# A change to a kernel

A Trainium2 kernel in Tile. Each change is traced through the code before it is run; then its result is given, and at the end why.

## The inputs

From the reference program:

~~~python
D_MODEL = 1024
BATCH = 1
SEQ = 256
DEPTH = 2
HEAD_DIM = 64
ATTN_HEADS = 8
ATTN_WIDTH = ATTN_HEADS * HEAD_DIM
GLA_HEADS = 4
GLA_DK = 64
GLA_DV = 128
GLA_K_WIDTH = GLA_HEADS * GLA_DK
GLA_V_WIDTH = GLA_HEADS * GLA_DV
GLA_GATE_RANK = 16
GLA_TAU = 16.0
GLA_CHUNK = 64
MIX_WIDTH = ATTN_WIDTH + GLA_V_WIDTH
IN_WIDTH = 3 * ATTN_WIDTH + 2 * GLA_K_WIDTH + 2 * GLA_V_WIDTH + GLA_GATE_RANK
D_FF = -(-8 * D_MODEL // (3 * 256)) * 256
ROPE_THETA = 500000.0
ROPE_DIM = HEAD_DIM // 4
DILATED_PATTERNS = ((128, 1), (512, 4), (2048, 16))
N_PATTERNS = len(DILATED_PATTERNS)
N_KEYS = DILATED_PATTERNS[0][0] // DILATED_PATTERNS[0][1] + 1
Q_BLOCK = 128
RMS_EPS = 1e-6
F32 = jnp.float32
DEPTH_2 = 1
N_HEADS_FOX = 8
N_HEADS_MOBA = 8
FOX_WIDTH = N_HEADS_FOX * HEAD_DIM
MOBA_WIDTH = N_HEADS_MOBA * HEAD_DIM
MIX_WIDTH_2 = FOX_WIDTH + MOBA_WIDTH
IN_WIDTH_2 = 3 * FOX_WIDTH + 3 * MOBA_WIDTH + N_HEADS_FOX
MOBA_BLOCK = 256
MOBA_TOPK = 3
MOBA_Q_CHUNK = 64
TOP_K = 4
def setup_inputs(seed=0):
    out = dict(first_inputs(seed))
    for name, value in second_inputs(seed + 1).items():
        if name != "x":
            out[name + "_2"] = value
    return out
def setup_inputs(seed=0):
    import zlib
    import numpy as np
    out = dict(_drawn_inputs(seed))
    spreads = {}
    factors = {'b_ada_2': 4.525,
     'g_pre_mix_2': 6.004,
     'g_post_mix_2': 5.861,
     'b_forget_2': 8.0,
     'rel_bias_2': 3.91,
     'g_pre_ffn_2': 2.726,
     'g_post_ffn_2': 8.0,
     'b_router_2': 6.478,
     'b_gate_up_2': 8.0,
     'b_down_2': 52.876}
    for name, (base, spread) in spreads.items():
        noise = np.random.default_rng([zlib.crc32(name.encode()), seed]).standard_normal(out[name].shape)
        drawn = base * np.exp(spread * noise) if base else spread * noise
        out[name] = jnp.asarray(drawn.astype(out[name].dtype))
    for name, factor in factors.items():
        out[name] = (out[name] * factor).astype(out[name].dtype)
    return out
~~~

## The kernel

This version passes the check below. Parts that the changes do not touch are left out, as marked.

~~~python
import math
from contextlib import ExitStack, contextmanager
import numpy as np
import concourse.bass as bass
import concourse.tile as tile
from concourse import mybir
F32 = mybir.dt.float32
BF16 = mybir.dt.bfloat16
F32R = mybir.dt.float32r
I32 = mybir.dt.int32
U32 = mybir.dt.uint32
AF = mybir.ActivationFunctionType
# ... lines 13 to 16 left out
P = 128
T = 256
D = 1024
KC = D // P
DFF = 2816
NF = DFF // P
NE = 32
NEG = -1e30
EPS = 1e-6
LEVELS = (128, 64, 32, 16, 8, 4, 2)
AHEAD = 2
# ... lines 28 to 34 stand in the diff
NCST = C_CAU + T
C_IOTA = P
def constants():
    c = np.zeros((P, NCST), np.float32)
    p = np.arange(P)
    half = 8
    inv = (np.float32(500000.0) ** (-(np.arange(half, dtype=np.float32) * np.float32(2.0)) / np.float32(16))).astype(np.float32)
    for t in range(2):
        ang = (p + P * t).astype(np.float32)[:, None] * inv[None, :]
        c[:, C_ROPE + 16 * t: C_ROPE + 16 * t + 8] = np.cos(ang)
        c[:, C_ROPE + 16 * t + 8: C_ROPE + 16 * t + 16] = np.sin(ang)
    dist = P + p[:, None] - np.arange(T)[None, :]
    mult = ((dist >= 0) & (dist <= 128)).astype(np.int64)
# ... lines 48 to 58 left out
    for i, n in enumerate(LEVELS):
# ... lines 60 to 64 left out
        same = (u // n) == (t // n)
# ... lines 66 to 81 left out
def kernel_body(ctx, tc, I, out, stop=None, dbg=None):
    nc = tc.nc
    V, S, G, TE = nc.vector, nc.scalar, nc.gpsimd, nc.tensor
    cpool = ctx.enter_context(tc.tile_pool(name="cpool", bufs=1))
    xpool = ctx.enter_context(tc.tile_pool(name="xpool", bufs=1))
    spool = ctx.enter_context(tc.tile_pool(name="spool", bufs=4))
# ... lines 88 to 92 left out
    order = {}
    def nm(s):
        uid[0] += 1
        return f"{s}_{uid[0]}"
    def ps():
        return psum.tile([P, 512], F32, tag="ps", name=nm("ps"))
    def wtile():
        return ring.tile([P, 2048], F32, tag="w", name=nm("w"))
    def small(n, tag, dtype=F32, bufs=4):
        return spool.tile([P, n], dtype, tag=tag, name=nm(tag), bufs=bufs)
    h = cpool.tile([P, 2, D], F32, tag="h", name="h")
    nc.sync.dma_start(h[:, 0, :], I["x"][0:P, :])
    idio = cpool.tile([P, 2 * P], F32, name="idio")
    nc.scalar.dma_start(idio, I["idio"])
    ident = idio[:, :P]
    mhalf = cpool.tile([P, 4], F32, name="mhalf")
    G.memset(mhalf, -0.5)
# ... lines 110 to 116 stand in the diff
    lastd = dram.tile([1, D], F32, name="lastd")
    homed = dram.tile([2, P, D], F32, name="homed")
    cumd = dram.tile([8, T], F32, name="cumd")
    def rstd_from(ss, width):
        n = ss.shape[1]
        r = small(4, "rstd")
        G.tensor_scalar(out=r[:, :n], in0=ss, scalar1=1.0 / width, scalar2=EPS, op0=ALU.mult, op1=ALU.add)
        G.tensor_tensor(out=r[:, :n], in0=r[:, :n], in1=mhalf[:, :n], op=ALU.pow)
        return r
    def square_sum(src, dst, scale=1.0):
        S.activation(jpool.tile([P, 512], BF16, tag="junk", name=nm("junk"))[:, :src.shape[1]], src, AF.Square, scale=scale, accum_out=dst)
    def rstd_row(halves, junk=None):
        ss, r = small(2, "ss"), small(4, "rstd")
        for i, a in enumerate(halves):
            if junk is None:
                square_sum(a, ss[:, i:i + 1], 1.0 / 32.0)
            else:
                S.activation(junk(), a, AF.Square, scale=1.0 / 32.0, accum_out=ss[:, i:i + 1])
        G.tensor_scalar(out=r[:, :1], in0=ss[:, 0:1], scalar1=ss[:, 1:2], scalar2=EPS, op0=ALU.add, op1=ALU.add)
        G.tensor_tensor(out=r[:, :1], in0=r[:, :1], in1=mhalf[:, :1], op=ALU.pow)
        return r
    def gain(row, queue=nc.scalar):
        g = npool.tile([P, D], F32, tag="gain", name=nm("gain"), bufs=3)
# ... lines 140 to 143 left out
    def normed(t, gn, dst=None, shift=None):
        xn = dst if dst is not None else npool.tile([P, D], F32, tag="xn", name=nm("xn"), bufs=3)
        if shift is not None:
            for a, b, g in zip(halves(xn), halves(h[:, t, :]), halves(gn)):
                V.tensor_tensor(out=a, in0=b, in1=g, op=ALU.mult)
        if gn is first_gain:
            ss = small(1, "ss1")
            S.activation(npool.tile([P, D], BF16, tag="mod", name=nm("junk")), h[:, t, :], AF.Square, accum_out=ss)
            r = rstd_from(ss, D)
        else:
            r = rstd_row(halves(h[:, t, :]))
        for i, a in enumerate(halves(xn)):
            if shift is not None:
                V.scalar_tensor_tensor(a, a, r[:, 0:1], halves(shift)[i], ALU.mult, ALU.add)
            else:
                order[V] = V.scalar_tensor_tensor(a, halves(h[:, t, :])[i], r[:, 0:1], halves(gn)[i], ALU.mult, ALU.mult)
        return xn
    class Split:
        def __init__(self, hi, lo):
            self.hi, self.lo = hi, lo
        def h(self, kc, tok=slice(0, T)):
            return self.hi[kc // 4][:, kc % 4, tok]
        def l(self, kc, tok=slice(0, T)):
            return self.lo[kc // 4][:, kc % 4, tok]
        def fill(self, src, groups, tok):
            for i, g in enumerate(groups):
                q = ps()
                for j in range(4):
                    TE.transpose(q[:, j * P:(j + 1) * P], src[:, (4 * i + j) * P:(4 * i + j + 1) * P], ident)
                qv = q.rearrange("p (a b) -> p a b", a=4)
                hv = self.hi[g][:, :, tok]
                order[S] = S.copy(hv, qv)
                order[V] = V.tensor_tensor(out=self.lo[g][:, :, tok], in0=qv, in1=hv.bitcast(F32), op=ALU.subtract)
# ... lines 177 to 180 left out
    def post_norm(t, banks, gp):
        r = rstd_row(banks)
        mg = npool.tile([P, D], F32, tag="xn", name=nm("mg"), bufs=3)
        for a, b, g in zip(halves(mg), banks, halves(gp)):
            V.tensor_tensor(out=a, in0=b, in1=g, op=ALU.mult)
        for a, b in zip(halves(h[:, t, :]), halves(mg)):
            V.scalar_tensor_tensor(a, b, r[:, 0:1], a, ALU.mult, ALU.add)
    class Piece:
        def __init__(self, raw, store=None):
            self.raw, self.store, self.w = raw, store, None
        def split(self):
            if self.w is None:
                if self.store is not None:
# ... lines 194 to 206 left out
        TE.matmul(o, lhsT=ah, rhs=bh, start=first, stop=False)
        TE.matmul(o, lhsT=al, rhs=bh, start=False, stop=False)
        order[TE] = TE.matmul(o, lhsT=ah, rhs=bl, start=False, stop=last)
# ... lines 210 to 225 left out
    def mm_tok(o, x, piece, k0, nk, ks, t):
        wh, wl = piece.split()
        for k in range(2):
            kc = k0 + k
# ... lines 230 to 233 left out
        for kc in range(KC):
# ... lines 235 to 237 left out
        for _ in range(n):
# ... lines 239 to 247 left out
    class First:
# ... lines 249 to 252 left out
        def load(self, parts=1):
            self.pieces = [load_tok(w, c, 0, parts) + load_tok(w, c, 4, parts) for w, c in self.at]
# ... lines 255 to 266 left out
        def run(self, x, stores, late, done):
# ... lines 268 to 274 left out
            for t in range(2):
                o = [ps(), ps()]
                for b, pieces in zip(o, self.pieces):
                    for i, p in enumerate(pieces):
                        mm_tok(b, x, p, 2 * i, KC, (0, KC - 1), t)
                    if then is not None:
# ... lines 281 to 286 left out
    def gemm_feat(w, c0, x, evac, todo):
        for i in range(2):
            for j, p in enumerate(load_feat(w, c0 + 256 * i)):
# ... lines 290 to 293 left out
    class Out:
# ... lines 295 to 297 left out
        def load(self, g):
            return [(half, 4 * g + 2 * i, p) for half in range(2) for i, p in enumerate(load_tok(self.w, half * 512, 4 * g))]
        def front(self, x, todo):
            self.banks = [[ps(), ps()] for _ in range(2)]
            for half, k0, p in self.load(0):
# ... lines 303 to 305 left out
            self.back = self.load(1)
        def rear(self, x, t, ready=None):
            for i, (half, k0, p) in enumerate(self.back):
                mm_tok(self.banks[t][half], x, p, k0, KC, (0, KC - 1), t)
                if i == 1 and ready is not None:
                    ready()
    def attention(qT, kbd, v1, bias, dst):
        sa, sb, sc = [], [], []
        for u in range(4):
# ... lines 315 to 317 left out
            def scores(t=t, h0=h0, nk=nk, st=st):
                s = st["s"] = mix.tile([P, 4, T], F32, tag="s", name=nm("s"), bufs=2)
                for pr in range(2):
# ... lines 321 to 324 left out
                    V.tensor_tensor(out=s[:, 2 * pr:2 * pr + 2, :nk], in0=qv, in1=bias(t, h0 + 2 * pr, 2), op=ALU.add)
# ... lines 326 to 329 left out
                for j in range(4):
                    S.activation(s[:, j, :nk], s[:, j, :nk], AF.Exp, bias=nmx[:, j:j + 1])
            def transposes(t=t, st=st):
                s = st["s"]
                pT = st["pT"] = mix.tile([P, 2, 4, P], F32, tag="pT", name=nm("pT"), bufs=2)
                for kt in range(t + 1):
                    q = ps()
                    for j in range(4):
                        TE.transpose(q[:, j * P:(j + 1) * P], s[:, j, kt * P:(kt + 1) * P], ident)
                    (V.tensor_copy if kt else S.copy)(pT[:, kt].rearrange("p a b -> p (a b)"), q)
# ... lines 340 to 349 left out
            sa.append(scores)
            sb.append(transposes)
            sc.append(values)
        return sa, sb, sc
    def qk_transpose(src, t, dst, diag, scale):
        q = ps()
        for b in range(4):
            TE.transpose(q[:, b * P:(b + 1) * P], src[:, b * P:(b + 1) * P], ident)
        qv = q.rearrange("p (b k) -> p b k", b=4)
        if diag:
            for a in range(2):
                rows = slice(64 * a, 64 * a + 64)
                (V.tensor_copy if a else S.copy)(dst[rows, :, a, toks(t)], qv[rows])
        else:
            S.activation(dst[:, :, toks(t)], qv, AF.Copy, scale=scale)
# ... lines 365 to 372 stand in the diff
        V.tensor_tensor(out=v[:, :, 0, :], in0=a[:, :, 0, :], in1=b[:, :, 1, :], op=ALU.subtract)
        V.tensor_tensor(out=v[:, :, 1, :], in0=a[:, :, 1, :], in1=b[:, :, 0, :], op=ALU.add)
    def log_sigmoid(dst, z, shape, post):
        e = mix.tile(shape, F32, tag="pT", name=nm("lse"), bufs=2)
        V.scalar_tensor_tensor(e, z, -1.0, z, ALU.mult, ALU.min)
        S.activation(e, e, AF.Exp)
        S.activation(e, e, AF.Ln, bias=1.0)
        V.scalar_tensor_tensor(e, z, 0.0, e, ALU.min, ALU.subtract)
        V.tensor_scalar_mul(dst, e, post)
    ada = {"at": 0, "m": None}
    def ada_step():
# ... lines 384 to 394 left out
        for k in range(4):
            w, c = r[:, k * 512:(k + 1) * 512], cond[:, 4 * half + k:4 * half + k + 1]
            if half + k:
                V.scalar_tensor_tensor(m, w, c, m, ALU.mult, ALU.add)
            else:
                V.tensor_scalar(out=m, in0=w, scalar1=c, scalar2=None, op0=ALU.mult)
        if half:
# ... lines 402 to 405 left out
            if i == 5:
                q = ps()
                TE.transpose(q[0:24, :P], col, ident)
                V.tensor_tensor(out=row, in0=row, in1=q[0:24, :P], op=ALU.add)
                nc.scalar.dma_start(modd.rearrange("a (b f) -> (a b) f", f=P)[4 * g - 20:4 * g + 4], row)
    def mod_row(part, tag="xn", bufs=3):
        g = npool.tile([P, D], F32, tag=tag, name=nm("mod"), bufs=bufs)
        nc.scalar.dma_start(g, modd[part].partition_broadcast(P))
        return g
    def mixer1(lay, x, start, late, done, ready, gains):
        w = I["w_in"][lay]
        todo = []
        def tile_(shape, tag, bufs=1, dtype=F32):
            return mix.tile(shape, dtype, tag=tag, name=nm(tag), bufs=bufs)
        def f32r(tag, bufs=1, n=1024):
# ... lines 421 to 426 left out
        G.memset(kbd, 0.0)
        def rotated(o, t):
            a = tile_([P, 512], "s", 2)
            S.copy(a, o)
# ... lines 431 to 435 left out
        todo.append(start.run(x, [lambda: (f32r("big", 4), f32r("big", 4))] * 2 + [lambda: (f32r("pT", 2), f32r("pT", 2)), lambda: (f32r("A"), f32r("sr"))], late, first))
# ... lines 437 to 440 left out
        G.memset(v1[:, :, :, 64:65], 1.0)
        att = tile_([P, 2, 512], "att")
        def bias(t, h0, n):
            b = cst[:, C_DIL + (P if t == 0 else 0):C_DIL + T]
            return b.unsqueeze(1).to_broadcast([P, n, (t + 1) * P])
        sa, sb, sc = attention(qT, kbd, v1, bias, att)
        todo += [sa[0], sa[1]]
        o = gemm_tok(w, 1024, x, todo)
        for t in range(2):
            S.copy(v1[:, t, :, :64], o[t].rearrange("p (a d) -> p a d", a=8))
# ... lines 451 to 454 left out
        S.copy(lowT, low)
        G.memset(lowT[32:33, :], 1.0)
        G.memset(wg, 0.0)
# ... lines 458 to 460 left out
        gl = tile_([P, 2, T], "gl", 1, F32R)
# ... lines 462 to 590 left out
    def ffn1(lay, x, start, late, done, ready):
# ... lines 592 to 603 left out
        for b in range(2, NF // 2):
            ws = [load_feat(I[name][lay], b * 256) for name in ("w_gate", "w_up")]
# ... lines 606 to 641 left out
        order = list(range(NF - 4, NF)) + list(range(NF - 8, NF - 4))
# ... lines 643 to 649 left out
    with ExitStack() as cx:
# ... lines 651 to 654 left out
            return Split(two(xpool.tile([P, KC, T], F32R, tag="xh", name=nm("xh"))), two(xpool.tile([P, KC, T], F32R, tag="xl", name=nm("xl"))))
# ... lines 656 to 667 left out
        def early():
# ... lines 669 to 671 left out
            rb = mix.tile([P, 8], F32, tag="kx", name="rb", bufs=2)
# ... lines 673 to 699 left out
        for lay in range(2):
# ... lines 701 to 707 left out
            nxt = xT()
            done = finish(lambda g=g: g["post"], lambda g=g: g["pre"], None, nxt)
            with tc.tile_pool(name="mix", bufs=1, side="right", reuse_waits="tile") as mix:
# ... lines 711 to 724 left out
            nxt = xT()
            done = finish(lambda g=g: g["post"], lambda g=g: g["pre"], (lambda g=g: g["shift"]) if lay else None, nxt)
            with tc.tile_pool(name="ffn", bufs=1, side="right", reuse_waits="tile") as ffn:
# ... lines 728 to 731 left out
        def mixer2(x, start, late, done):
            w = I["w_in_2"]
            todo = []
            def tile_(shape, tag, bufs=1, dtype=F32):
                return mix.tile(shape, dtype, tag=tag, name=nm(tag), bufs=bufs)
# ... lines 737 to 787 left out
            ba, bb, bc = attention(qT_b, kbd_b, v1_b, bias_b, att[1])
# ... lines 789 to 806 left out
            def rear():
# ... lines 808 to 818 left out
                rest = done(1, end.banks[1])
# ... lines 820 to 842 left out
        def late_mix(late=late):
# ... lines 844 to 847 left out
            V.scalar_tensor_tensor(g["pre"], mod_row(4), 1.0, g["pre"], ALU.add, ALU.mult)
# ... lines 849 to 853 left out
            G.tensor_tensor(out=gf[:, 0:8], in0=gf[:, 0:8], in1=gf[:, 8:16], op=ALU.mult)
# ... lines 855 to 859 left out
        xm = xpool.tile([P, 2, D], F32, tag="xh", name="xm")
        xf = xpool.tile([P, KC, T], F32, tag="xl", name="xf")
        def shifted_bias():
            rc, q = g["router"], ps()
            for kc in range(KC):
                TE.matmul(q[:, :NE], lhsT=g["gf"][:, 16 + kc:17 + kc].to_broadcast([P, P]), rhs=rc[:, kc * NE:(kc + 1) * NE], start=kc == 0, stop=kc == KC - 1)
            b = rc[:, KC * NE:KC * NE + NE]
            V.tensor_tensor(out=b, in0=b, in1=q[:, :NE], op=ALU.add)
        def done(t, banks):
# ... lines 869 to 871 left out
            mg = npool.tile([P, D], F32, tag="xn", name=nm("mg"), bufs=3)
            ht, xt = halves(h[:, t, :]), halves(xm[:, t, :])
            for a, b, c in zip(halves(mg), banks, halves(g["post"])):
                order["mg"] = V.tensor_tensor(out=a, in0=b, in1=c, op=ALU.mult)
            def rest():
                for i, a in enumerate(halves(mg)):
                    V.scalar_tensor_tensor(ht[i], a, r[:, 0:1], ht[i], ALU.mult, ALU.add)
                    V.tensor_tensor(out=xt[i], in0=ht[i], in1=halves(g["pre"])[i], op=ALU.mult)
                g.setdefault("r", []).append(rstd_row(ht))
            return rest
        def columns(t):
            for c in range(0, KC, 4):
                q = ps()
                for j in range(4):
                    TE.transpose(q[:, j * P:(j + 1) * P], xm[:, t, (c + j) * P:(c + j + 1) * P], ident)
                S.copy(xf[:, c:c + 4, toks(t)], q.rearrange("p (a b) -> p a b", a=4))
        def rows(t):
            for a, b in zip(halves(xm[:, t, :]), halves(g["shift"])):
                V.scalar_tensor_tensor(a, a, g["r"][t][:, 0:1], b, ALU.mult, ALU.add)
        iot = idio[:, C_IOTA:C_IOTA + NE]
        def logits(t):
            if t == 0:
                rw = g["rw"] = npool.tile([P, 512], F32, tag="xn", name="rw", bufs=3)
                G.memset(rw[:, :P], 1.0)
                g["xt"] = [ps() for _ in range(2)]
                g["lg"] = []
            q = ps()
            for kc in range(KC):
                order[TE] = TE.matmul(q[:, :NE], lhsT=xf[:, kc, t * P:(t + 1) * P], rhs=g["router"][:, kc * NE:(kc + 1) * NE], start=kc == 0, stop=kc == KC - 1)
            g["lg"].append(q)
        def route(t):
            rw, q, br = g["rw"], g["lg"][t], g["router"][:, KC * NE:KC * NE + NE]
            sel, lg, ex = (rw[:, P + NE * (3 * t + i):P + NE * (3 * t + i + 1)] for i in range(3))
            V.scalar_tensor_tensor(lg, q[:, :NE], g["r"][t][:, 0:1], br, ALU.mult, ALU.add)
            top = spool.tile([P, 8], F32, tag="top", name=nm("top"), bufs=1)
            V.max(top, lg)
            ntop = spool.tile([P, 1], F32, tag="ntop", name=nm("ntop"), bufs=2)
            V.tensor_scalar_mul(ntop, top[:, 0:1], -1.0)
            eg = spool.tile([P, 4], F32, tag="eg", name=nm("eg"), bufs=1)
            se = spool.tile([P, 1], F32, tag="se", name=nm("se"), bufs=2)
            S.activation(eg, top[:, 0:4], AF.Exp, bias=ntop[:, 0:1], accum_out=se)
            S.activation(ex, lg, AF.Exp, bias=ntop[:, 0:1])
            ix = spool.tile([P, 8], U32, tag="ix", name=nm("ix"), bufs=1)
            V.max_index(ix, top, lg)
            ixf = spool.tile([P, 8], F32, tag="ixf", name=nm("ixf"), bufs=1)
            V.tensor_scalar_add(ixf, ix, 1.0)
            V.tensor_scalar(out=sel, in0=iot, scalar1=ixf[:, 0:1], scalar2=None, op0=ALU.is_equal)
            for j in range(1, 4):
                V.scalar_tensor_tensor(sel, iot, ixf[:, j:j + 1], sel, ALU.is_equal, ALU.add)
            g.setdefault("gates", []).append((ex, se, sel))
        def gates(t):
            ex, se, sel = g["gates"][t]
            V.reciprocal(se, se)
            V.scalar_tensor_tensor(gate[:, t, :], ex, se[:, 0:1], sel, ALU.mult, ALU.mult)
        def onehot(dst, slot0, pm, g=None):
            order[V] = V.tensor_scalar(out=dst, in0=idio[:, C_IOTA + slot0:C_IOTA + slot0 + dst.shape[1]], scalar1=pm, scalar2=g, op0=ALU.is_equal,
                            op1=ALU.bypass if g is None else ALU.mult)
# ... lines 929 to 939 stand in the diff
            ones = rw[:, :P]
            sel = [rw[:, P + 3 * NE * i:P + 3 * NE * i + NE] for i in range(2)]
            q = ps()
            if t:
                TE.matmul(q[:, :NE], lhsT=ones, rhs=sel[0], start=True, stop=False)
            TE.matmul(q[:, :NE], lhsT=tri, rhs=sel[t], start=t == 0, stop=True)
            V.scalar_tensor_tensor(posm[:, t, :], q[:, :NE], 1.0, sel[t], ALU.add, ALU.mult)
            if t:
                q = ps()
                for i in range(2):
                    TE.matmul(q[:, :NE], lhsT=ones, rhs=sel[i], start=i == 0, stop=i == 1)
                V.tensor_copy(cnt[:, :NE], q[:, :NE])
                V.tensor_reduce(out=cnt[:, NE:NE + 1], in_=q[:, :NE], axis=AX.X, op=ALU.max)
        mixb = cx.enter_context(tc.tile_pool(name="mixb", bufs=1))
        with tc.tile_pool(name="mix", bufs=1, side="right", reuse_waits="tile") as mix:
# ... lines 955 to 957 left out
        def etile():
            i = RING2[turn[0] % len(RING2)]
# ... lines 960 to 962 left out
            if i == HOME:
                return cpool.tile([P, 2048], F32, tag="h", name=nm("w2"))
            return (ring2 if i < 8 else ring3).tile([P, 2048], F32, tag=f"w{i}", name=nm("w2"))
        class Expert:
            def __init__(self, up, down, split=False, queue=nc.sync):
                self.up, self.down, self.ws, self.wd, self.split, self.queue = up, down, [], [], split, queue
            def load(self, n):
                for _ in range(n):
                    r = etile()
                    if len(self.ws) < KC:
                        self.queue.dma_start(r, self.up(len(self.ws)))
                        self.ws.append(r)
                    else:
                        k = len(self.wd)
                        if self.split and k == KC // 2 - 1:
                            for i in range(2):
                                self.queue.dma_start(r[:, i * D:(i + 1) * D], self.down(k).rearrange("(p k) f -> p k f", k=2)[:, i])
                        else:
                            self.queue.dma_start(r.rearrange("p (k f) -> p k f", k=2), self.down(k).rearrange("(p k) f -> p k f", k=2))
                        self.wd.append(r)
            def rest(self):
                self.load(KC + KC // 2 - len(self.ws) - len(self.wd))
        def expert(e):
            return Expert(lambda kc: I["w_gate_up"][e, kc * P:(kc + 1) * P, :], lambda b: I["w_down_2"][e, b * 256:(b + 1) * 256, :], e == NE - 1)
        first = expert(0)
        first.load(EARLY)
        rear()
        if stop == "mix2":
            return dump(h)
    with ExitStack() as cx:
        mo = cx.enter_context(tc.tile_pool(name="mo", bufs=2, reuse_waits="tile"))
        for t in range(2):
            nc.scalar.dma_start(homed[t], h[:, t, :])
        bb = mo.tile([P, 2, 512], F32R, name="bb", bufs=1)
        now = mo.tile([P, 6, NE], F32, name="now", bufs=1)
        qe = mo.tile([P, 2, NE], F32, name="qe", bufs=1)
# ... lines 999 to 1009 stand in the diff
            for kc in kcs:
                for b in range(2):
                    for a in range(2):
# ... lines 1013 to 1018 stand in the diff
            for b in range(2):
                TE.matmul(banks[b], lhsT=pick.rearrange("p a n -> p (a n)"), rhs=bb[:, b, :], start=False, stop=False)
# ... lines 1021 to 1033 stand in the diff
            for i in range(4):
                TE.transpose(q[:, i * P:(i + 1) * P], av[:, i // 2, i % 2, :], ident)
            aT = mo2.tile([P, 4, P], F32, tag="aT", name=nm("aT"), bufs=1)
            S.copy(aT.rearrange("p a b -> p (a b)"), q)
            qs = [ps(), ps()]
            at = [slice(64 * (b ^ j), 64 * (b ^ j) + 64) for b in range(2)]
            for f in range(KC):
                for b, q in enumerate(qs):
                    c0 = (f % 2) * D + b * 512
                    TE.matmul(q[at[b], :], lhsT=aT[:, f % 4, 64 * (f // 4):64 * (f // 4) + 64], rhs=wd[f // 2][:, c0:c0 + 512], start=f == 0, stop=f == KC - 1)
            for b, q in enumerate(qs):
                S.copy(y[0][at[b], b, :], q[at[b], :])
                V.tensor_tensor(out=y[1][at[b], b, :], in0=q[at[b], :], in1=y[0][at[b], b, :].bitcast(F32), op=ALU.subtract)
        def places():
# ... lines 1048 to 1054 stand in the diff
            return pT
# ... lines 1056 to 1062 stand in the diff
                    copy(gs[64 * i:64 * i + 64, j:j + 1], q[64 * j:64 * j + 64, j:j + 1])
            return gs
        def turned(pT, pg):
            n = pg.shape[2]
            q = ps()
            for t in range(2):
                TE.transpose(q[0:n, t * P:(t + 1) * P], pg[:, t, :], ident)
            S.copy(pT[0:n, :], q[0:n, :T])
        def sums(q, pT, y, t, b, first):
            for i in range(2):
                TE.matmul(q, lhsT=pT[:, b, toks(t)], rhs=y[i][:, b, :], start=first and i == 0, stop=i == 1)
        def combine(pT, y):
            for t in range(2):
                for b, a in enumerate(halves(acc[:, t, :])):
                    q = ps()
                    sums(q, pT, y, t, b, True)
                    V.tensor_tensor(out=a, in0=a, in1=q, op=ALU.add)
        def carry(banks, again=False):
            for t in range(2):
                for a, q in zip(halves(acc[:, t, :]), banks[t]):
                    if again:
                        TE.matmul(q, lhsT=ident, rhs=a, start=False, stop=True)
                    TE.matmul(q, lhsT=ident, rhs=a, start=True, stop=False)
        def extra_xt(slot0, pm):
            op = mo.tile([P, 2, 32], F32R, tag="opos", name=nm("opos"), bufs=1)
            for t in range(2):
                onehot(op[:, t, :], slot0, pm(t))
            xt = mo2.tile([P, KC, 32], F32, tag="aT", name=nm("oxt"), bufs=1)
            q = ps()
            for kc in range(KC):
                for t in range(2):
                    for i, part in enumerate((xmh, xml)):
                        TE.matmul(q[:, 32 * kc:32 * kc + 32], lhsT=part[:, t, kc * P:(kc + 1) * P], rhs=op[:, t, :], start=t + i == 0, stop=t + i == 2)
            S.copy(xt.rearrange("p k n -> p (k n)"), q[:, :KC * 32])
            return xt
        def extra_in(a, xt, sel, ws):
            banks = [ps()[:, :256] for _ in range(2)]
            for b in range(2):
                for i in range(4):
                    TE.matmul(banks[b][32 * i:32 * i + 32, :], lhsT=sel(i // 2).to_broadcast([P, 32]),
                              rhs=bb[:, b, 256 * (i % 2):256 * (i % 2) + 256].bitcast(F32), start=True, stop=False)
            for kc in range(KC):
                for b in range(2):
                    for i in range(4):
                        c0 = b * D + 256 * i
                        TE.matmul(banks[b][32 * i:32 * i + 32, :], lhsT=xt[:, kc, :], rhs=ws[kc][:, c0:c0 + 256], start=False, stop=kc == KC - 1)
            act(a, banks)
        def combine4(pT, y):
            for t in range(2):
                for i in range(4):
                    q, r, a = ps()[:, :256], slice(32 * i, 32 * i + 32), acc[:, t, 256 * i:256 * i + 256]
                    TE.matmul(q, lhsT=pT[r, toks(t)], rhs=y[r, :], start=True, stop=True)
# ... lines 1115 to 1122 stand in the diff
            q = ps()
            for j in range(2):
                TE.transpose(q[:, j * P:(j + 1) * P], a.rearrange("p (n k) -> p k n", k=2)[:, j, :], ident)
            aT = mo2.tile([P, 4, P], F32, tag="aT", name=nm("oaT"), bufs=1)
            aT, oy = aT[:, :2, :], aT[:, 2:, :].rearrange("p a b -> p (a b)")
            S.copy(aT.rearrange("p a b -> p (a b)"), q[:, :256])
            oT = mo2.tile([P, T], F32, tag="oT", name=nm("oT"), bufs=1)
            turned(oT, pg)
            q = ps()[:, :256]
            for f in range(KC):
                for i in range(4):
                    c0 = (f % 2) * D + 256 * i
# ... lines 1135 to 1160 stand in the diff
            with tc.If(most > P):
# ... lines 1162 to 1224 stand in the diff
                    ahead = places(), slot_gates(e + 1)
                if j == 0:
                    if last is not None:
                        combine(*last)
                    if e == NE // 2:
                        g4, bd = [mo.tile([P, 2, 512], F32, tag=tag, name=nm(tag), bufs=1) for tag in ("yh", "yl")]
                        g4, bd = g4[:, :, :P], bd[:, 0, :256]
                        gT = mo2.tile([P, T], F32, tag="oT", name="gT", bufs=1)
                        nc.scalar.dma_start(bd, I["b_down"])
                        for t in range(2):
                            G.tensor_copy(g4[:, t, :].rearrange("p (a b) -> p a b", a=4), copies4(gate[:, t, :]))
                        turned(gT, g4)
                        combine4(gT, bd)
                    y = [mo.tile([P, 2, 512], F32R, tag=tag, name=nm(tag), bufs=1) for tag in ("yh", "yl")]
                if e + 1 == NE:
                    fin = [[psum.tile([P, 512], F32, tag="g1", name=nm("fin")) for _ in range(2)] for _ in range(2)]
                    carry(fin)
            g2(a, w.wd, y, j)
            with tc.If(n > 64):
                extra_out(more[0], 64, pm, gt, w.wd)
                with tc.If(n > 96):
# ... lines 1246 to 1256 stand in the diff
        for t in range(2):
            for b, q in enumerate(fin[t]):
                sums(q, *last, t, b, False)
            r.append(rstd_row(fin[t], lambda: mo2.tile([P, 512], F32, tag="g", name=nm("junk"), bufs=1)))
            for a, q, g in zip(halves(acc[:, t, :]), fin[t], halves(gp2)):
                V.tensor_tensor(out=a, in0=q, in1=g, op=ALU.mult)
        for t in range(2):
            for a, b, o in zip(halves(acc[:, t, :]), halves(home[:, t, :]), halves(out[t * P:(t + 1) * P, :])):
                V.scalar_tensor_tensor(b, a, r[t][:, 0:1], b, ALU.mult, ALU.add)
                nc.sync.dma_start(o, b)
def quarters(b):
    return b.reshape(b.shape[0], 4, -1).transpose(1, 0, 2).reshape(4 * b.shape[0], -1)
def layout(inputs):
    a = {k: np.ascontiguousarray(v) for k, v in inputs.items()}
    return {
# ... lines 1272 to 1279 left out
        "w_gate_up": a["w_gate_up_2"][0], "b_gate_up": quarters(a["b_gate_up_2"][0]), "w_down_2": a["w_down_2"][0], "b_down": quarters(a["b_down_2"][0]),
    }
_OUTS = [((T, D), "float32")]
def kernel(**inputs):
# ... lines 1284 to 1291 left out
    out = nc.dram_tensor("out_0_dram", (T, D), F32, kind="ExternalOutput").ap()
# ... lines 1293 to 1296 left out
    return r.results[0]["out_0_dram"].reshape(1, T, D)
~~~

## The check

Each version is built for the chip and then run in the instruction-level simulator with its race detector on. The run must end, and the outputs must be finite and agree with the reference within bounds. A version can fail by a data race, a semaphore race, a deadlock, NaN or inf, wrong values, a read of memory that it has not written, or a refusal by the build. The simulator fills memory that was never written with NaN and refuses most reads of bytes that still belong to an earlier tile. Tile gives a tile its slot at its first write; tiles of one tag take their slots in the order in which the code first writes them, while other ready work may be reordered; a deadlock over slots is found when the kernel is built. The race detector takes semaphore waits and drains, with what follows from them, as order. Queue order serves between TensorE's matmuls and transposes, except in the row-tile case below; on another engine it does not order a compute instruction's write after an earlier compute instruction's read, whatever the distance. It also counts as data races, when nothing orders them, two engines on one PSUM bank and 32-partition quadrant, reads included; two matmuls from different row tiles of one tiling mode into one bank and quadrant; and two Pool instructions in which different Q7 cores both read or both write the same 16 partitions, the cores being counted from each operand's start partition. A wait on an engine's compute instruction covers its earlier compute instructions. Most reads of SBUF or PSUM bytes last written under another tensor's name are refused, padding included.

## Change 1, to the kernel above

~~~diff
--- before.py
+++ after.py
@@ -28,7 +28,6 @@
 HOME = 99
 RING2 = (-1, 0, 1, -1, 2, 3, 4, 5, 6, 7, -1, -1, 8, 9, 10, 11, 12, HOME)
 EARLY = 10
-MANY = 30
 C_ROPE = 0
 C_DIL = C_ROPE + 32
 C_CAU = C_DIL + T
@@ -110,7 +109,7 @@
     gate = cpool.tile([P, 2, NE], F32, name="gate")
     posm = cpool.tile([P, 2, NE], F32, name="posm")
     cnt = cpool.tile([P, NE + 1], I32, name="cnt")
-    pos = cpool.tile([P, 2, P], F32R, name="pos")
+    pos = cpool.tile([P, 2, 2 * P], F32R, name="pos")
     posf = pos.bitcast(F32)
     toep = dram.tile([P, 8, 384], F32, name="toep")
     modd = dram.tile([6, D], F32, name="modd")
@@ -365,8 +364,8 @@
     def rope(src, t):
         v = src.rearrange("p (a c) -> p a c", a=8)[:, :, :16].rearrange("p a (b c) -> p a b c", b=2)
         cs = cst[:, C_ROPE + 16 * t:C_ROPE + 16 * t + 16]
-        a = spool.tile([P, 8, 2, 8], F32, tag="ropea", name=nm("ra"), bufs=1)
-        b = spool.tile([P, 8, 2, 8], F32, tag="ropeb", name=nm("rb"), bufs=1)
+        a = mix.tile([P, 8, 2, 8], F32, tag="ropea", name=nm("ra"), bufs=1)
+        b = mix.tile([P, 8, 2, 8], F32, tag="ropeb", name=nm("rb"), bufs=1)
         ab = [P, 8, 2, 8]
         V.tensor_tensor(out=a, in0=v, in1=cs[:, 0:8].unsqueeze(1).unsqueeze(1).to_broadcast(ab), op=ALU.mult)
         V.tensor_tensor(out=b, in0=v, in1=cs[:, 8:16].unsqueeze(1).unsqueeze(1).to_broadcast(ab), op=ALU.mult)
@@ -929,11 +928,12 @@
         def spread(e, ts=(0, 1)):
             for j in range(2):
                 for t in ts:
-                    onehot(pos[:, t, 64 * j:64 * j + 64], 0, posm[:, t, e + j:e + j + 1])
+                    for i in range(2 if e else 1):
+                        onehot(pos[:, t, P * i + 64 * j:P * i + 64 * j + 64], 64 * i, posm[:, t, e + j:e + j + 1])
         def first_up(ts=(0, 1), kcs=range(KC)):
             for kc in kcs:
                 for t in ts:
-                    TE.matmul(g["xt"][kc // 4][:, P * (kc % 4):P * (kc % 4) + P], lhsT=xm[:, t, kc * P:(kc + 1) * P], rhs=posf[:, t, :],
+                    TE.matmul(g["xt"][kc // 4][:, P * (kc % 4):P * (kc % 4) + P], lhsT=xm[:, t, kc * P:(kc + 1) * P], rhs=posf[:, t, :P],
                               start=kc % 4 + t == 0, stop=kc % 4 + t == 4)
         def slots(t):
             rw, tri = g["rw"], g["router"][:, KC * NE + NE:]
@@ -999,11 +999,6 @@
         xmh = mo.tile([P, 2, D], F32R, name="xmh", bufs=1)
         xml = xpool.tile([P, 2, D], F32R, tag="xl", name="xml")
         mo2 = cx.enter_context(tc.tile_pool(name="mo2", bufs=2, reuse_waits="tile"))
-        ball = mo.tile([P, 2, 512], F32, tag="yh", name="ball", bufs=1)
-        for i in range(2):
-            nc.sync.dma_start(ball[64 * i:64 * i + 64], I["b_gate_up"].rearrange("(b r) f -> r b f", b=2))
-        S.copy(bb, ball)
-        V.tensor_sub(bb[64:], ball[64:], bb[64:].bitcast(F32))
         V.tensor_tensor(out=qe.rearrange("p a e -> p (a e)"), in0=ident[:, :64], in1=ident[:, 64:], op=ALU.add)
         ring3 = cx.enter_context(tc.tile_pool(name="ring3", bufs=1, reuse_waits="tile"))
         def g1(banks, xt, ws, kcs):
@@ -1013,6 +1008,12 @@
                         c0 = b * D + a * 512
                         order[TE] = TE.matmul(banks[b][64 * a:64 * a + 64, :], lhsT=xt[:, kc, :], rhs=ws[kc][:, c0:c0 + 512], start=kc == 0, stop=kc == KC - 1)
         ARMS = [mybir.EngineType.PE, mybir.EngineType.Activation, mybir.EngineType.DVE]
+        def load_bias():
+            ball = mo.tile([P, 2, 512], F32, tag="yh", name="ball", bufs=1)
+            for i in range(2):
+                nc.sync.dma_start(ball[64 * i:64 * i + 64], I["b_gate_up"].rearrange("(b r) f -> r b f", b=2))
+            S.copy(bb, ball)
+            V.tensor_sub(bb[64:], ball[64:], bb[64:].bitcast(F32))
         def bias(banks, e):
             pick = mo.tile([P, 2, 64], F32R, tag="pick", name=nm("pick"), bufs=1)
             order[G] = G.tensor_copy(pick, qe[:, :, e:e + 1].to_broadcast([P, 2, 64]))
@@ -1021,13 +1022,13 @@
         def act(a, banks, gs=None):
             gl, ln = banks
             V.tensor_scalar(out=a, in0=gl, scalar1=7.0, scalar2=None, op0=ALU.min)
-            S.activation(gl, a, AF.Sigmoid, scale=1.702)
+            order[S] = S.activation(gl, a, AF.Sigmoid, scale=1.702)
             V.tensor_scalar(out=ln, in0=ln, scalar1=7.0, scalar2=-7.0, op0=ALU.min, op1=ALU.max)
             if gs is None:
                 V.tensor_tensor(out=a, in0=a, in1=gl, op=ALU.mult)
             else:
                 V.scalar_tensor_tensor(a, a, gs, gl, ALU.mult, ALU.mult)
-            V.scalar_tensor_tensor(a, ln, 1.0, a, ALU.add, ALU.mult)
+            order[V] = V.scalar_tensor_tensor(a, ln, 1.0, a, ALU.add, ALU.mult)
         def g2(a, wd, y, j):
             q = ps()
             av = a.rearrange("p (b n k) -> p b k n", b=2, k=2)
@@ -1048,7 +1049,7 @@
             pT = mo2.tile([P, 2, T], F32R, tag="pT", name=nm("pT"), bufs=2)
             q = ps()
             for t in range(2):
-                TE.transpose(q[:, t * P:(t + 1) * P], posf[:, t, :], ident)
+                TE.transpose(q[:, t * P:(t + 1) * P], posf[:, t, :P], ident)
             S.copy(pT[:, 0, :], q[:, :T])
             S.copy(pT[0:64, 1, :], q[64:128, :T])
             V.tensor_copy(pT[64:128, 1, :], q[0:64, :T])
@@ -1056,7 +1057,7 @@
         def slot_gates(e):
             q = ps()
             for t in range(2):
-                TE.matmul(q[:, 0:2], lhsT=posf[:, t, :], rhs=gate[:, t, e:e + 2], start=t == 0, stop=t == 1)
+                TE.matmul(q[:, 0:2], lhsT=posf[:, t, :P], rhs=gate[:, t, e:e + 2], start=t == 0, stop=t == 1)
             gs = mo2.tile([P, 2], F32, tag="gs", name=nm("gs"), bufs=2)
             for j in range(2):
                 for i, copy in enumerate((S.copy, V.tensor_copy)):
@@ -1115,8 +1116,10 @@
                     V.tensor_tensor(out=a, in0=a, in1=q, op=ALU.add)
         def copies4(v):
             return v.unsqueeze(1).to_broadcast([P, 4, 32])
-        def extra_out(a, slot0, pm, gt, wd):
-            pg = mo2.tile([P, 512], F32, tag="g", name=nm("opg"), bufs=1)[:, :256].rearrange("p (a b) -> p a b", a=2)
+        def extra_out(a, slot0, pm, gt, wd, pg=None):
+            if pg is None:
+                pg = mo2.tile([P, 512], F32, tag="g", name=nm("opg"), bufs=1)[:, :256]
+            pg = pg.rearrange("p (a b) -> p a b", a=2)
             for t in range(2):
                 V.tensor_scalar(out=pg[:, t, :].rearrange("p (a b) -> p a b", a=4), in0=copies4(idio[:, C_IOTA + slot0:C_IOTA + slot0 + 32]),
                                 scalar1=pm(t), scalar2=gt(t), op0=ALU.is_equal, op1=ALU.mult)
@@ -1135,26 +1138,35 @@
                     TE.matmul(q[32 * i:32 * i + 32, :], lhsT=aT[:, f % 2, 32 * (f // 2):32 * (f // 2) + 32], rhs=wd[f // 2][:, c0:c0 + 256], start=f == 0, stop=f == KC - 1)
             S.copy(oy, q)
             combine4(oT, oy)
-        def gathered(banks):
-            xt = mo.tile([P, KC, P], F32, tag="xt", name=nm("xt"), bufs=1)
+        def pick_up(banks=None):
+            n = 2 if banks is None else 4
+            if banks is None:
+                banks = [ps() for _ in range(4)]
+                for kc in range(KC):
+                    for t in range(2):
+                        for i, part in enumerate((xmh, xml)):
+                            TE.matmul(banks[kc // 2][:, T * (kc % 2):T * (kc % 2) + T], lhsT=part[:, t, kc * P:(kc + 1) * P], rhs=pos[:, t, :],
+                                      start=kc % 2 + t + i == 0, stop=kc % 2 + t + i == 3)
+            x = mo.tile([P, KC, T], F32, tag="xt", name=nm("xt"), bufs=1)
             for i, q in enumerate(banks):
-                order.setdefault("up", []).append((V.tensor_copy if i % 2 else S.copy)(xt[:, 4 * i:4 * i + 4, :].rearrange("p a b -> p (a b)"), q))
-            return xt
-        def pick_up():
-            banks = [ps() for _ in range(2)]
-            for kc in range(KC):
-                for t in range(2):
-                    for i, part in enumerate((xmh, xml)):
-                        TE.matmul(banks[kc // 4][:, P * (kc % 4):P * (kc % 4) + P], lhsT=part[:, t, kc * P:(kc + 1) * P], rhs=pos[:, t, :],
-                                  start=kc % 4 + t + i == 0, stop=kc % 4 + t + i == 5)
-            return gathered(banks)
+                (V.tensor_copy if i % 2 else S.copy)(x[:, n * i:n * i + n, :512 // n], q.rearrange("p (a b) -> p a b", a=n))
+            return x
         def begin(e, w):
             banks = [psum.tile([P, 512], F32, tag="g1", name=nm("g1")) for _ in range(2)]
             xe = xt[:, :, 64 * (e % 2):64 * (e % 2) + 64]
             g1(banks, xe, w.ws, range(AHEAD))
-            bias(banks, e)
-            return w, banks, xe
-        def many():
+            if e:
+                bias(banks, e)
+            return w, banks, xe, xt[:, :, P + 64 * (e % 2):P + 64 * (e % 2) + 64]
+        def count(e):
+            ne = spool.tile([1, 1], I32, tag="ne", name=nm("ne"), bufs=2)
+            if e > 1:
+                with tc.issue_after(order[G].ins):
+                    G.tensor_copy(ne, cnt[0:1, e:e + 1])
+            else:
+                G.tensor_copy(ne, cnt[0:1, e:e + 1])
+            return nc.values_load(ne[0:1, 0:1], engines=ARMS, min_val=0, max_val=T)
+        def many(spare):
             cmax = spool.tile([1, 1], I32, tag="ne", name="cmax", bufs=2)
             V.tensor_copy(cmax, cnt[0:1, NE:NE + 1])
             most = nc.values_load(cmax[0:1, 0:1], min_val=0, max_val=T)
@@ -1162,63 +1174,69 @@
                 V.tensor_scalar_add(now[:, 0:2, :], posm, -128.0)
                 V.tensor_copy(now[:, 2:4, :], gate)
                 V.tensor_copy(now[:, 4:6, :], qe)
+                a1, pg = spare[:, :256], spare[:, 256:]
                 with tc.For_i(0, NE, 1) as ei:
                     w = Expert(lambda kc: I["w_gate_up"][bass.ds(ei, 1), kc * P:(kc + 1) * P, :].rearrange("o p f -> (o p) f"),
                                lambda b: I["w_down_2"][bass.ds(ei, 1), b * 256:(b + 1) * 256, :].rearrange("o p f -> (o p) f"))
                     w.rest()
                     for c in range(4):
-                        a1 = mo2.tile([P, 256], F32, tag="og", name=nm("og"), bufs=2)
                         extra_in(a1, extra_xt(32 * c, lambda t: now[:, t, 0:1]), lambda q: now[:, 4 + q, 0:1], w.ws)
-                        extra_out(a1, 32 * c, lambda t: now[:, t, 0:1], lambda t: now[:, 2 + t, 0:1], w.wd)
+                        extra_out(a1, 32 * c, lambda t: now[:, t, 0:1], lambda t: now[:, 2 + t, 0:1], w.wd, pg)
                     then = mo2.tile([P, T], F32, tag="oT", name="then", bufs=1)[:, :6 * NE].rearrange("p (a e) -> p a e", a=6)
                     V.tensor_copy(then[:, :, :NE - 1], now[:, :, 1:])
                     V.tensor_copy(now[:, :, :NE - 1], then[:, :, :NE - 1])
             turn[0] -= KC + KC // 2
-        xt = gathered(g["xt"])
+        xt = pick_up(g["xt"])
         dense.close()
         psum = ctx.enter_context(tc.tile_pool(name="psum2", bufs=4, space=PSUM))
         first.rest()
         nxt = begin(0, first)
         with tc.issue_after(order[TE].ins):
             ahead = places(), slot_gates(0)
-        with tc.issue_after(order["up"][0].ins), tc.issue_after(order["up"][1].ins):
-            for t in range(2):
-                S.copy(xmh[:, t, :], xm[:, t, :])
-                V.tensor_sub(xml[:, t, :], xm[:, t, :], xmh[:, t, :].bitcast(F32))
-        acc = xpool.tile([P, 2, D], F32, tag="xh", name="acc")
-        G.memset(acc, 0.0)
+        n = count(0)
         y = last = None
         for e in range(NE):
             j = e % 2
-            w, banks, xe = nxt
+            w, banks, xe, xs = nxt
             if j == 0:
                 pT, gs = ahead
             if j and e + 1 < NE:
                 spread(e + 1)
-            g1(banks, xe, w.ws, range(AHEAD, KC))
+            if e == 0:
+                load_bias()
+                g1(banks, xe, w.ws, range(AHEAD, KC - 1))
+                bias(banks, 0)
+            g1(banks, xe, w.ws, range(KC - 1 if e == 0 else AHEAD, KC))
             through = order[TE].ins
-            ne = spool.tile([1, 1], I32, tag="ne", name=nm("ne"), bufs=2)
-            with tc.issue_after(order[G].ins):
-                G.tensor_copy(ne, cnt[0:1, e:e + 1])
-            n = nc.values_load(ne[0:1, 0:1], engines=ARMS, min_val=0, max_val=T)
             if e + 1 < NE:
                 nw = expert(e + 1)
-                nw.load(len(RING2) - KC - KC // 2 if e + 1 == MANY else KC + KC // 2)
+                nw.rest()
             a = mo2.tile([P, 512], F32, tag="g", name=nm("g"), bufs=1)
             act(a, banks, gs[:, j:j + 1])
+            if e == 0:
+                with tc.issue_after(order[S].ins), tc.issue_after(order[V].ins):
+                    for t in range(2):
+                        S.copy(xmh[:, t, :], xm[:, t, :])
+                        V.tensor_sub(xml[:, t, :], xm[:, t, :], xmh[:, t, :].bitcast(F32))
+                acc = xpool.tile([P, 2, D], F32, tag="xh", name="acc")
+                G.memset(acc, 0.0)
             more = [mo2.tile([P, 256], F32, tag="og", name=nm("og"), bufs=2) for _ in range(2)]
             pm, gt = (lambda t: posm[:, t, e:e + 1]), (lambda t: gate[:, t, e:e + 1])
             sel = lambda q: qe[:, q, e:e + 1]
             with tc.If(n > 64):
-                extra_in(more[0], extra_xt(64, pm), sel, w.ws)
+                extra_in(more[0], xs[:, :, 0:32] if e > 1 else extra_xt(64, pm), sel, w.ws)
                 with tc.If(n > 96):
-                    extra_in(more[1], extra_xt(96, pm), sel, w.ws)
+                    extra_in(more[1], xs[:, :, 32:64] if e > 1 else extra_xt(96, pm), sel, w.ws)
             if e + 1 == NE:
-                gp2 = mo.tile([P, D], F32, tag="xt", name="gp2", bufs=1)
+                gp2 = mo.tile([P, 2 * D], F32, tag="xt", name="gp2", bufs=1)
+                gp2, spare = gp2[:, :D], gp2[:, D:D + 512]
                 nc.scalar.dma_start(gp2, lastd[0].partition_broadcast(P))
                 home = etile().rearrange("p (t d) -> p t d", t=2)
                 for t in range(2):
                     nc.sync.dma_start(home[:, t, :], homed[t])
+                many(spare)
+            if e + 1 < NE:
+                after = count(e + 1)
             with tc.issue_after(through):
                 if j and e + 1 < NE:
                     xt = pick_up()
@@ -1246,11 +1264,9 @@
                     extra_out(more[1], 96, pm, gt, w.wd)
                 if e + 1 == NE:
                     carry(fin, True)
-            if e + 1 == MANY:
-                many()
-                nw.rest()
             if e + 1 < NE:
                 nxt = begin(e + 1, nw)
+                n = after
             if j:
                 last = pT, y
         r = []
~~~

### Trace

1. Hunks in order.
- `MANY` is deleted.
- `pos` grows to `[P, 2, 2 * P]` F32R, 1 KiB more per partition.
- `rope` takes "ropea"/"ropeb" from `mix` instead of `spool`.
- `spread` writes a second 128-column half for e > 0; `first_up`, `places` and `slot_gates` slice `:P`.
- The `ball`/`bb` block becomes `load_bias()`.
- `act` records `order[S]` and `order[V]`.
- `extra_out` takes an optional `pg`.
- `gathered` merges into `pick_up`, with four ps banks and `xt` of `[P, KC, T]`.
- `begin` skips the bias for e = 0 and returns a fourth slice; `count` is new; `many` takes `spare`.
- In the loop: the `xmh`/`xml`/`acc` writes and bias 0 move into e = 0, `gp2` doubles, `many` moves to e = 31, and `n` is loaded one trip ahead.

2. Is any use of `MANY` left? Its two uses, in `nw.load(...)` and `if e + 1 == MANY`, are both removed. No other printed line names it.

3. `pos` columns 128:256: who writes them before a read? `spread(0)` uses `range(1)`, so only 0:128 is written. The full-width reader is `rhs=pos[:, t, :]` in `pick_up()`, first met at e = 1. There `if j and e + 1 < NE: spread(e + 1)` runs first as `spread(2)`. It writes, for j = 0, 1 and i = 0, 1, columns 0:64, 128:192, 64:128 and 192:256 for both t. All 256 are written. The iota operand for i = 1 is `idio[:, 192:256]`, the end of a 256-wide tile, so it is in bounds. The narrow readers use `:P`.

4. Meaning of the second half. For e > 1, `begin` returns `xt[:, :, P + 64 * (e % 2) : ... + 64]`. Expert 2 gets 128:192 and expert 3 gets 192:256, which match the columns `spread` fills with slots 64..127. `extra_in` takes `xs[:, :, 0:32]` for slots 64..95 and `32:64` for 96..127, the same slots as `extra_xt(64)` and `extra_xt(96)`. For e = 0 and 1 the unwritten half is sliced but not read, because `if e > 1 else extra_xt(...)` selects the other operand.

5. `pick_up` banks. `banks[kc // 2]`, offset `T * (kc % 2)`, width 256: two regions fill 512 fp32, one bank. The start flag holds only at kc even, t = 0, i = 0. At kc odd the first matmul has no start, finds its columns' bits cleared and overwrites, as the Trainium skill's PSUM page states for disjoint columns. The stop flag is at kc odd, t = 1, i = 1, the last of eight matmuls. The copies use n = 2, `x[:, 2i:2i+2, :256]`. With `g["xt"]`, n = 4 and the copies write `x[:, 4i:4i+4, :128]` from both old banks. The shapes agree.

6. Do four ps tiles at once deadlock? `psum2` has `bufs=4`, so "ps" has four slots and "g1" four, eight banks. The four banks are written in kc order, and the earlier ps tiles all have their readers earlier in the code. The copies need the `xt` slot, whose readers are the pair's `g1` calls and the `extra_in` of the same e, all written before `pick_up()`. No cycle is left.

7. Bias for expert 0. `begin(0)` runs kc 0, 1 with start at kc 0. At e = 0 `load_bias()` writes `bb`, `g1` runs kc 2..6, then `bias(banks, 0)` with `start=False, stop=False`, then kc 7 with stop. Start precedes and stop follows, so the sum is intact. Is `bb` read earlier? The other readers are later `bias` calls and `extra_in`, after this point. `ball` (tag "yh") is first written before `y`, `g4` and the rest of that tag. The two DMAs fill partitions 0..63 and 64..127, so `S.copy(bb, ball)` reads written bytes.

8. `xmh`/`xml`/`acc` in trip 0. The first readers of the split are `extra_xt` inside `tc.If(n > 64)`, lower in the code, and `pick_up` at e = 1. `acc` shares tag "xh" with `xm`; its memset follows the last `xm` reads. `combine4` in trip 0 comes after the memset. `order[S]` and `order[V]` are set in the `act` call directly above, outside any If.

9. `count`. `order[G]` is needed for e > 1 only; the first such call is `count(2)` in trip 1, after `bias(banks, 0)` set it. `n = after` sits at the end of trip e, after the second `tc.If(n > 64)` of that trip. Trip 31 makes no new count. "ne" has two slots; each is consumed by its `values_load`. Two counts are live for a short part of a trip, a small register cost.

10. `many` at e = 31: which live tiles could it overwrite or wait on? Live then are, among others, `a` (tag "g", one slot), `more` (both "og" slots), `y`, `pT` and `w.wd`. An allocation of "g" or "og" inside the loop would wait on `g2` and `extra_out`, written later. The change passes `pg` and `a1` from `spare`, so neither is allocated. "opos", "aT" and "oT" are free at that point. `spare` is columns 1024:1536 of the 2048-wide `gp2`, disjoint from the DMA into `:D`. `act` writes `a1` before `extra_out` reads it, and `pg` is written for both t before `turned` reads it.

11. Ring slots in `many`. If the turn starts at 0, expert 31 uses turns 372..383, positions 12..17, 0, 1 for `ws` and 2..5 for `wd`. `home` takes position 6. `many` takes positions 7..17 and 0: expert 30's finished tiles, then `ws[0..6]` of expert 31, whose readers `g1` and `extra_in` precede. Positions 2..5 are untouched. The start does not matter: offsets 13..24 after expert 31's first tile wrap at 18 onto 0..6, never 8..11. The handling of entry -1 is in left-out lines.

12. `carry(fin)` reads `acc` after `many`, so the overflow contributions are included. The pair (28, 29) was combined at e = 30. `gp2` reuses tag "xt" at 8 KiB, the same size as `xt`; its last readers precede it.

13. `rope` in `mix`: `log_sigmoid` already names `mix` the same way, and the printed mixers run inside a `with ... as mix`. Space: the expert phase gains 1 KiB (`pos`) plus 4 KiB (`xt`) less 1 KiB (`spool`), so 4 KiB net. The mixer phase gains 1 KiB. The total cannot be formed from the printed lines.

14. Weighing. No fault was followed to a failure. The riskiest new access is the full-width `pos`/`xt` read, closed by `for i in range(2 if e else 1)` together with `if e > 1 else extra_xt`. Next is `many` beside live `a` and `more`, closed by `spare`. What remains open is SBUF room, with +4 KiB that cannot be summed. A pass is forecast.

Verdict before the run: it passes the check (chance of passing: 77 in 100).

### Result

The version passed the check. It also gave the right result on a Trainium2 chip.

## Why change 1 passed

A near version deadlocked:

~~~text
DeadlockException: Deadlock detected!
Tile opg_3476_22823 (needed by I-22666, BassTileConditionalBlock from kernel.py::1171) is waiting for a slot of tag 'g' of pool 'mo2' (bufs=1); all of that tag's slots are held by g_3451_22477.
If the tiles on a line above must be live at the same time, raise bufs= for their tag or give some of them another tag.
  line 1305, in kernel: with tile.TileContext(nc) as tc:
~~~

From that version to this one (the hunks that bear on the fault; one other is left out):

~~~diff
--- before.py
+++ after.py
@@ -1117,6 +1117,8 @@
         def copies4(v):
             return v.unsqueeze(1).to_broadcast([P, 4, 32])
-        def extra_out(a, slot0, pm, gt, wd):
-            pg = mo2.tile([P, 512], F32, tag="g", name=nm("opg"), bufs=1)[:, :256].rearrange("p (a b) -> p a b", a=2)
+        def extra_out(a, slot0, pm, gt, wd, pg=None):
+            if pg is None:
+                pg = mo2.tile([P, 512], F32, tag="g", name=nm("opg"), bufs=1)[:, :256]
+            pg = pg.rearrange("p (a b) -> p a b", a=2)
             for t in range(2):
                 V.tensor_scalar(out=pg[:, t, :].rearrange("p (a b) -> p a b", a=4), in0=copies4(idio[:, C_IOTA + slot0:C_IOTA + slot0 + 32]),
@@ -1165,5 +1167,5 @@
                 G.tensor_copy(ne, cnt[0:1, e:e + 1])
             return nc.values_load(ne[0:1, 0:1], engines=ARMS, min_val=0, max_val=T)
-        def many(a1):
+        def many(spare):
             cmax = spool.tile([1, 1], I32, tag="ne", name="cmax", bufs=2)
             V.tensor_copy(cmax, cnt[0:1, NE:NE + 1])
@@ -1173,4 +1175,5 @@
                 V.tensor_copy(now[:, 2:4, :], gate)
                 V.tensor_copy(now[:, 4:6, :], qe)
+                a1, pg = spare[:, :256], spare[:, 256:]
                 with tc.For_i(0, NE, 1) as ei:
                     w = Expert(lambda kc: I["w_gate_up"][bass.ds(ei, 1), kc * P:(kc + 1) * P, :].rearrange("o p f -> (o p) f"),
@@ -1179,5 +1182,5 @@
                     for c in range(4):
                         extra_in(a1, extra_xt(32 * c, lambda t: now[:, t, 0:1]), lambda q: now[:, 4 + q, 0:1], w.ws)
-                        extra_out(a1, 32 * c, lambda t: now[:, t, 0:1], lambda t: now[:, 2 + t, 0:1], w.wd)
+                        extra_out(a1, 32 * c, lambda t: now[:, t, 0:1], lambda t: now[:, 2 + t, 0:1], w.wd, pg)
                     then = mo2.tile([P, T], F32, tag="oT", name="then", bufs=1)[:, :6 * NE].rearrange("p (a e) -> p a e", a=6)
                     V.tensor_copy(then[:, :, :NE - 1], now[:, :, 1:])
@@ -1226,5 +1230,5 @@
             if e + 1 == NE:
                 gp2 = mo.tile([P, 2 * D], F32, tag="xt", name="gp2", bufs=1)
-                gp2, spare = gp2[:, :D], gp2[:, D:D + 256]
+                gp2, spare = gp2[:, :D], gp2[:, D:D + 512]
                 nc.scalar.dma_start(gp2, lastd[0].partition_broadcast(P))
                 home = etile().rearrange("p (t d) -> p t d", t=2)
~~~

The place most likely to break is `many`, now called inside trip 31 between the write of `a` and `g2(a, w.wd, y, j)`. `a` holds the only slot of tag "g" in `mo2` (`bufs=1`) until `g2` reads it. A tile of tag "g" first written inside `many` would need that slot, while `many` stands before `g2` in the code.

The near version did this. Its `extra_out(a1, 32 * c, ...)` inside `many` passed no `pg` and allocated `opg` from tag "g". The message says so: `opg_3476_22823`, needed by a conditional block, waits for tag 'g' of pool 'mo2' (bufs=1), held by `g_3451_22477`. That this holder is the `a` of trip 31 is likely; the message gives only the tile's name.

Here `a1, pg = spare[:, :256], spare[:, 256:]` hands `extra_out` both buffers out of `gp2`, `if pg is None` skips the allocation, and `spare` is 512 wide to hold them. The ordinary `extra_out(more[0], ...)` calls still allocate `opg`, but after `g2`, the last reader of `a`. In the old kernel `many()` also stood after `g2`. The rule, a one-slot tag cannot hold two tiles that must be live together, comes from the message.

One hunk of the near diff is left out, so what it changes cannot be read here.

The trace in hindsight. Step 10 decided it: it named the wait of "g" or "og" on `g2` and closed it with `spare`, the cause the near version shows. Step 9 understates in "Two counts are live for a short part of a trip": `n` also drives the second `tc.If(n > 64)` after `after = count(e + 1)`, so both span `g2` and, before it, `pick_up` in odd trips or `combine` in even ones, most of the trip's rear. This is harmless.

Step 11's ring positions are right only on its stated assumption; the entry -1 and `etile` lines are left out. Step 13 rested on a total it could not form; the pass settles that space fits. The chip's right result is stated for this version; whether that run entered `many` is not shown.

To carry over. When a block is moved before the last reader of a tile from a one-slot tag, check every tile that the block and its helpers allocate from that tag; give the helper another buffer, as `pg` does here.
